# A change to a kernel

A Trainium2 kernel in Tile. Each change is traced through the code before it is run; then its result is given, and at the end why.

## The inputs

From the reference program:

~~~python
D_MODEL = 2048
BATCH = 1
SEQ = 128
DEPTH = 2
DEC_BATCH = 1
DEC_SEQ = 256
PAST_LEN = 128
GRID_W = 64
D_ATT = 1024
D_HY = 1024
D_MIX = D_ATT + D_HY
HEAD_DIM = 128
N_HEADS = D_ATT // HEAD_DIM
N_KV_HEADS = 4
GROUP = N_HEADS // N_KV_HEADS
D_KV = N_KV_HEADS * HEAD_DIM
Q_BLOCK = 128
ROPE_THETA = 10000.0
ROPE_PAIRS_AXIS = HEAD_DIM // 4
SHORT_CONV = 3
POS_BANDS = 16
POS_EMB = 1 + 2 * POS_BANDS
FILT_HID = 64
DECAY_TARGET = 1e-2
FAST_DECAY_PCT = 0.3
SLOW_DECAY_PCT = 1.5
DECAY_SHIFT = 0.05
EPS = 1e-6
SPLIT_Q = D_ATT
SPLIT_K = SPLIT_Q + D_KV
SPLIT_V = SPLIT_K + D_KV
SPLIT_GA = SPLIT_V + D_ATT
SPLIT_HY = SPLIT_GA + 3 * D_HY
D_IN = SPLIT_HY + D_HY
kernel_name = "hymba_attn_hyena_prefix_dit_step"
_drawn_inputs = setup_inputs
def setup_inputs(seed: int = 0) -> dict:
    key = jax.random.key(seed)
    ks = jax.random.split(key, 26)
    def nrm(k, shape, s):
        return jax.random.normal(k, shape, jnp.float32) * s
    return {
        "x_prompt": nrm(ks[0], (BATCH, SEQ, D_MODEL), 1.0),
        "x_sample": nrm(ks[1], (DEC_BATCH, DEC_SEQ, D_MODEL), 1.0),
        "cache_k": nrm(ks[2], (DEC_BATCH, DEPTH, PAST_LEN, N_KV_HEADS, HEAD_DIM), 1.0),
        "cache_v": nrm(ks[3], (DEC_BATCH, DEPTH, PAST_LEN, N_KV_HEADS, HEAD_DIM), 1.0),
        "c": nrm(ks[4], (DEC_BATCH, D_MODEL), 1.0),
        "c_ctx": nrm(ks[5], (D_MODEL,), 1.0),
        "norm_g": 1.0 + nrm(ks[6], (DEPTH, D_MODEL), 0.1),
        "w_ada": nrm(ks[7], (DEPTH, D_MODEL, 3 * D_MODEL), 0.02),
        "b_ada": nrm(ks[8], (DEPTH, 3 * D_MODEL), 0.01),
        "w_in": nrm(ks[9], (DEPTH, D_MODEL, D_IN), D_MODEL ** -0.5),
        "q_norm_g": 1.0 + nrm(ks[10], (DEPTH, HEAD_DIM), 0.1),
        "k_norm_g": 1.0 + nrm(ks[11], (DEPTH, HEAD_DIM), 0.1),
        "conv_w": nrm(ks[12], (DEPTH, SHORT_CONV, 3 * D_HY), 0.5),
        "conv_b": nrm(ks[13], (DEPTH, 3 * D_HY), 0.02),
        "filt_w1": nrm(ks[14], (DEPTH, POS_EMB, FILT_HID), POS_EMB ** -0.5),
        "filt_b1": nrm(ks[15], (DEPTH, FILT_HID), 0.02),
        "filt_w2": nrm(ks[16], (DEPTH, FILT_HID, FILT_HID), FILT_HID ** -0.5),
        "filt_b2": nrm(ks[17], (DEPTH, FILT_HID), 0.02),
        "filt_w3": nrm(ks[18], (DEPTH, FILT_HID, 2 * D_HY), 0.02),
        "filt_freq": 1.0 + nrm(ks[19], (DEPTH, FILT_HID), 0.1),
        "hy_bias": nrm(ks[20], (DEPTH, D_HY), 0.1),
        "w_out": nrm(ks[21], (DEPTH, D_MIX, D_MODEL), D_MIX ** -0.5),
        "final_norm_g": 1.0 + nrm(ks[22], (D_MODEL,), 0.1),
    }
def setup_inputs(seed=0):
    import zlib
    import numpy as np
    out = dict(_drawn_inputs(seed))
    spreads = {}
    factors = {'cache_k': 3.094,
     'b_ada': 4.805,
     'q_norm_g': 8.0,
     'conv_b': 5.052,
     'filt_b1': 4.094,
     'filt_b2': 3.885}
    for name, (base, spread) in spreads.items():
        noise = np.random.default_rng([zlib.crc32(name.encode()), seed]).standard_normal(out[name].shape)
        drawn = base * np.exp(spread * noise) if base else spread * noise
        out[name] = __import__('jax').numpy.asarray(drawn.astype(out[name].dtype))
    for name, factor in factors.items():
        out[name] = (out[name] * factor).astype(out[name].dtype)
    return out
~~~

## The kernel

This version passes the check below.

~~~python
import math
from contextlib import ExitStack
import numpy as np
import concourse.bass as bass
import concourse.tile as tile
from concourse import mybir
from concourse._compat import with_exitstack
F32 = mybir.dt.float32
F32R = mybir.dt.float32r
AF = mybir.ActivationFunctionType
ALU = mybir.AluOpType
AX = mybir.AxisListType
PSUM = bass.MemoryType.PSUM
DRAM = bass.MemoryType.DRAM
D = 2048
KT = 16
LAT = 256
CTX = 128
T = LAT + CTX
HD = 128
EPS = 1e-6
SCALE = 1.0 / math.sqrt(HD)
GRID_W = 64
NL = 2
RAWB = 7
HIB = 4
LOB = 3
PAB = 1
HOW = 'PDPDDDPDDDGGDDDD'
SQ = 3
MAINB = 4
AH = 2
START = 'aaaaaaaaaaaaaaaaakaaaaqaaaakaaqaakaaqakq'
AB = 1
AB0 = 1
FIN = 0
EB = 0.8
W0, W1, W2, W3, W4 = 6, 8, 4, 24, 0
R_Q = [0, 0, 0, 0, 2, 2, 4, 5]
R_X0 = [5, 6] * 4
R_X1 = [5, 6] * 2 + [5] + [4, 4, 4, 3] + [2, 1, 0, 0, 1, 2, 2]
R_G = [2, 1, 1, 0, 0, 1, 3, 4, 4, 6, 6, 6, 6, 6, 5, 0]
R_O = [3] + [5] * 14 + [0]
R_1 = [0] * 12 + [4] * 21 + [1] * 14 + [6] * 5 + [0] * 20
P_0 = [1] * 6 + [0] * 19 + [1] * 6 + [0] * 33
GAP_L, GAP_P = (0, 1, 3, 7, 8, 9, 11, 12), (5, 6)
P_1 = [0] * 72
BUD = 2.0
V_C, V_BADA, V_NG, V_FG, V_CONV, V_QK, V_F = 0, 32, 128, 160, 176, 368, 624
V_W = 627
C_FL, C_IL, C_FC, C_IC, C_RC, C_RS, C_ID, C_TN = 0, 512, 768, 1024, 1280, 1408, 1664, 1792
C_W = 1795
INV2PI = 1.0 / (2.0 * math.pi)
MAGIC = 12582912.0
PI_A = 6.28125
PI_B = float(np.float32(2.0 * math.pi - 6.28125))
PI_B = float(np.frombuffer((np.frombuffer(np.float32(PI_B).tobytes(), np.uint32) & np.uint32(0xFFFFF000)).tobytes(), np.float32)[0])
PI_C = float(np.float32(2.0 * math.pi - 6.28125 - PI_B))
PI_CLAMP = 3.1415925
@with_exitstack
def step_kernel(ctx, tc, xT, vec, cst, delta, zfeat, fw, ada, wb, wc, wo, ck, cv, qk1, yT, nk, nv):
    nc = tc.nc
    pool = lambda name, bufs, **k: ctx.enter_context(tc.tile_pool(name=name, bufs=bufs, **k))
    one = pool("one", 1)
    hip = pool("hip", HIB)
    lop = pool("lop", LOB)
    tp = pool("tp", 3)
    xp = pool("xp", 3)
    sm = pool("sm", 4)
    accs_p = pool("accs_p", PAB)
    accp = pool("accp", 8, space=PSUM)
    adap = accp
    bgp = accp
    dram = pool("dram", 1, space=DRAM)
    XM = one.tile([128, KT, T], F32, name="XM")
    class Quarters:
        def __init__(self, name):
            self.name, self.t = name, [None] * 4
        def buffer(self, j):
            return hpool.tile([128, 1536], F32, name=f"{self.name}{j}b", tag=f"{self.name}{j}")[:, 0:1024]
        def __getitem__(self, key):
            p, kt, c = key
            j = kt // 4
            if self.t[j] is None:
                self.t[j] = hpool.tile([128, 4, T], F32R, name=f"{self.name}{j}", tag=f"{self.name}{j}")
            return self.t[j][p, kt % 4, c]
    pool("gapp", 1).tile([128, 8], F32, name="gap")
    hpool = pool("hpool", 1)
    hh, hl = Quarters("hh"), Quarters("hl")
    C = one.tile([128, C_W], F32, name="C")
    V = one.tile([128, V_W], F32, name="V")
    P1 = one.tile([128, 3072], F32, name="P1")
    P2 = one.tile([128, 4096], F32, name="P2")
    P3 = one.tile([128, 3072], F32, name="P3")
    P4 = one.tile([128, 2560], F32, name="P4")
    acc2 = one.tile([128, T], F32, name="acc2")
    rs = acc2
    scT = one.tile([128, KT, 32], F32, name="scT")
    ones = one.tile([128, 128], F32, name="ones")
    eps = one.tile([128, 1], F32, name="eps")
    mod = [one.tile([128, 48, 2], F32, name=f"mod{l}") for l in range(NL)]
    asc = [one.tile([128, KT, 2], F32, name=f"asc{l}") for l in range(NL)]
    Hd = [[dram.tile([128, 6, 512], F32, name=f"Hd{l}{h}") for h in range(2)] for l in range(NL)]
    x1d = dram.tile([KT, 128, T], F32, name="x1d")
    ident = C[:, C_ID:C_ID + 128]
    FL = C[:, C_FL:C_FL + 512].rearrange("p (s e f) -> p s e f", s=2, e=2)
    ILe = C[:, C_IL:C_IL + 256].rearrange("p (s t) -> p s t", s=2)
    FC = C[:, C_FC:C_FC + 256].rearrange("p (s f) -> p s f", s=2)
    IC = C[:, C_IC:C_IC + 256].rearrange("p (s t) -> p s t", s=2)
    ROPC = C[:, C_RC:C_RC + 128].rearrange("p (m i) -> p m i", m=2)
    ROPS = C[:, C_RS:C_RS + 256].rearrange("p (m d) -> p m d", m=2)
    BADA = V[:, V_BADA:V_BADA + 96].rearrange("p (l f) -> p l f", l=2)
    NG = V[:, V_NG:V_NG + 32].rearrange("p (l f) -> p l f", l=2)
    FG = V[:, V_FG:V_FG + 16]
    CONV = V[:, V_CONV:V_CONV + 192].rearrange("p (l f k) -> p l f k", l=2, k=4)
    QKG = V[:, V_QK:V_QK + 256].rearrange("p (s d) -> p s d", s=2)
    mm = nc.tensor.matmul
    SEG = ((0, LAT, 0), (LAT, T, 1))
    def bg_bank():
        return bgp.tile([128, 512], F32, name="bgb", tag="bk")
    def tt():
        return tp.tile([128, 512], F32, name="tt", tag="tt")
    units = []
    state = {"load": 0, "step": 0, "main": 0, "ada": 0, "owe": 0, "pe": 0}
    held = {"main": 0}
    free = [one.tile([128, 1024], F32, name=f"raw{n}") for n in range(RAWB)]
    hbuf = []
    class Unit:
        def __init__(self, src, kind, **kw):
            self.src, self.kind, self.kw = src, kind, kw
            self.raw, self.nxt, self.dq, self.pe = [None, None], None, 0, 0
            self.mid, self.of, self.inter, self.done = False, None, [], False
            self.lim = [0, 0]
            self.hi, self.lo = [None, None], [None, None]
    def fetch(u, h, of=None):
        u.raw[h] = free.pop(0)
        if of:
            u.of = of
            held[of] += 1
        nc.sync.dma_start(out=u.raw[h], in_=u.src[:, h * 1024:(h + 1) * 1024])
    def release(u, h):
        if u.of == "spare":
            spare.append(u.raw[h])
        elif u.of == "early" and u.lim[h]:
            hbuf.append((u.raw[h], u.lim[h]))
        else:
            free.append(u.raw[h])
        if u.of == "main":
            held["main"] -= 1
    def load_start():
        while state["load"] < 2 * len(units):
            i, h = divmod(state["load"], 2)
            u = units[i]
            ok = [n for n, (_, lim) in enumerate(hbuf) if i <= lim]
            if ok:
                u.of = "early"
                u.raw[h], u.lim[h] = hbuf.pop(ok[0])
                nc.sync.dma_start(out=u.raw[h], in_=u.src[:, h * 1024:(h + 1) * 1024])
            elif free:
                fetch(u, h)
            else:
                break
            if h == 1 and 4 <= i < 8:
                x_load(i - 4)
            state["load"] += 1
    def load_main():
        load_start()
        if state["load"] == 2 * len(units):
            while free and held["main"] < MAINB and state["main"] < 2 * len(mains):
                i, h = divmod(state["main"], 2)
                fetch(mains[i], h, "main")
                state["main"] += 1
    def load_ada(n, p):
        state["pe"] += p
        if state["pe"] and by_pe and len(free) > 1:
            state["pe"] -= 1
            u = by_pe.pop(0)
            for h in range(2):
                fetch(u, h)
            on_pe.append(u)
        while by_dve and len(vq) < n and free:
            i, h = divmod(state["ada"], 2)
            u = by_dve[0]
            fetch(u, h)
            ada_acc(u, h)
            state["ada"] += 1
            if h == 1:
                by_dve.pop(0)
    def split_hi(u, h):
        if u is None or u.kind == "ada" or u.hi[h] is not None:
            return
        if u.raw[h] is None:
            load_main()
        u.hi[h] = hip.tile([128, 1024], F32R, name="hi", tag="hi")
        nc.scalar.copy(u.hi[h], u.raw[h])
    def split_lo(u, h):
        if u is None or u.kind == "ada" or u.lo[h] is not None:
            return
        u.lo[h] = lop.tile([128, 1024], F32R, name="lo", tag="lo")
        nc.vector.tensor_tensor(u.lo[h], u.raw[h], u.hi[h].bitcast(F32), ALU.subtract)
        release(u, h)
    def split(u, h):
        split_hi(u, h)
        split_lo(u, h)
    bg = []
    urgent = []
    fins = []
    def add(fn, cost, after=0):
        bg.append((state["step"] + after, cost, fn))
    def run_urgent():
        now = [x for x in urgent if x[0] <= state["step"]]
        urgent[:] = [x for x in urgent if x[0] > state["step"]]
        for _, fn in now:
            fn()
    def run_fins():
        while fins and fins[0][0] <= state["step"]:
            fins.pop(0)[1]()
    def run_bg(budget):
        run_fins()
        run_urgent()
        run_hq()
        while bg and budget > 0 and bg[0][0] <= state["step"]:
            _, cost, fn = bg.pop(0)
            fn()
            budget -= cost
    def drain_bg():
        while fins:
            fins.pop(0)[1]()
        while urgent:
            urgent.sort(key=lambda x: x[0])
            urgent.pop(0)[1]()
        while bg:
            bg.pop(0)[2]()
    ada_bank = {}
    def ada_mm(u):
        l, ch, kc = u.kw["l"], u.kw["ch"], u.kw["kc"]
        if kc == 0:
            ada_bank[0] = adap.tile([128, 512], F32, name="adab", tag="bk")
        part = ada_bank[0]
        u.done = True
        for t in range(4):
            mm(part[32 * t:32 * t + 32, :], scT[:, kc * 4 + t, :], u.raw[t // 2][:, (t % 2) * 512:(t % 2 + 1) * 512],
               start=(kc == 0), stop=(kc == 3))
        for h in range(2):
            release(u, h)
        if kc == 3:
            v = ((1, 3), (1, 7)).index((l, ch)) if u.of == "spare" else -1
            sb = tt() if v < 0 else accs_p.tile([128, 512], F32, name=f"pa{v}", tag=f"pa{v}")
            nc.scalar.copy(sb, part)
            (fins if FIN else urgent).append((state["step"] + 1, lambda: ada_fin(l, ch, sb)))
    def ada_fin(l, ch, sb):
        if True:
            tb = bg_bank()
            for f in range(4):
                nc.tensor.transpose(tb[:, f * 128:(f + 1) * 128], sb[:, f * 128:(f + 1) * 128], ident)
            red = sm.tile([128, 4, 2], F32, name="red", tag="red")
            nc.vector.tensor_reduce(
                out=red, in_=tb.rearrange("p (f t w) -> p f w t", f=4, t=4)[:, :, 0:2, :], op=ALU.add, axis=AX.X)
            f0 = ch * 4
            nc.vector.tensor_tensor(mod[l][:, f0:f0 + 4, :], red,
                                    BADA[:, l, f0:f0 + 4].unsqueeze(2).to_broadcast([128, 4, 2]), ALU.add)
            if 4 <= ch < 8:
                scale_gain(l, f0)
            if l == 0 and ch < 8:
                ready(ch % 4)
    got, hq = [0] * 4, []
    def ready(j):
        got[j] += 1
        if got[j] == 3:
            for n, ks in enumerate(((0,), (1,), (2,), (3,)) if j < 3 else ((0, 1), (2, 3))):
                hq.append((state["step"] + n * (j < 3), j, [4 * j + k for k in ks]))
    def run_hq(j=-1):
        while hq and (hq[0][0] <= state["step"] or hq[0][1] <= j):
            make_h(0, hq.pop(0)[2])
    def have_rstd():
        rstd2()
        for j in range(4):
            ready(j)
    pacc, sums = {}, []
    def run_sums():
        while sums:
            sums.pop(0)()
    vq, by_pe, by_dve, on_pe = [], [], [], []
    def ada_acc(u, h):
        l, ch, kc = u.kw["l"], u.kw["ch"], u.kw["kc"]
        if kc == 0 and h == 0:
            pacc[0] = {"left": 32}
        st = pacc[0]
        def done():
            st["left"] -= 1
            if st["left"] % 4 == 0:
                release(u, h)
            if st["left"] == 0:
                sums.append(lambda: ada_sum(l, ch, st))
                urgent.append((state["step"] + 1, run_sums))
        def op(t, v):
            if v not in st:
                st[v] = accs_p.tile([128, 512], F32, name=f"pa{v}", tag=f"pa{v}")
            acc = st[v]
            w = u.raw[h][:, t * 512:(t + 1) * 512]
            k = kc * 4 + 2 * h + t
            sc = scT[:, k, v:v + 1]
            if k == 0:
                nc.vector.tensor_scalar(acc, w, sc, None, ALU.mult)
            else:
                nc.vector.scalar_tensor_tensor(out=acc, in0=w, scalar=sc, in1=acc, op0=ALU.mult, op1=ALU.add)
            done()
        for t in range(2):
            for v in range(2):
                vq.append((kc + h + t + v == 0, lambda t=t, v=v: op(t, v)))
    def run_q(n):
        n += state["owe"]
        while n and vq and not (sums and vq[0][0]):
            vq.pop(0)[1]()
            n -= 1
        state["owe"] = min(n, 2)
    def ada_sum(l, ch, acc):
        b = bg_bank()
        for v in range(2):
            for h in range(2):
                o = 64 * v + 32 * h
                mm(b[o:o + 32, 0:256], ones[:, 0:32], acc[v][:, h * 256:(h + 1) * 256], start=True, stop=True)
        sb = tt()
        nc.scalar.copy(sb[:, 0:256], b[:, 0:256])
        urgent.append((state["step"] + 1, lambda: ada_fin2(l, ch, sb)))
    def ada_fin2(l, ch, sb):
        tb = bg_bank()
        for f in range(2):
            nc.tensor.transpose(tb[:, f * 128:(f + 1) * 128], sb[:, f * 128:(f + 1) * 128], ident)
        f0 = ch * 4
        for v in range(2):
            nc.vector.tensor_tensor(
                mod[l][:, f0:f0 + 4, v].rearrange("p (h f) -> p h f", h=2),
                tb[:, 0:256].rearrange("p (f v h w) -> p v h f w", f=2, v=2, h=2)[:, v, :, :, 0],
                BADA[:, l, f0:f0 + 4].rearrange("p (h f) -> p h f", h=2), ALU.add)
        if 4 <= ch < 8:
            scale_gain(l, f0)
    def scale_gain(l, f0):
        k0 = f0 - 16
        nc.vector.scalar_tensor_tensor(
            out=asc[l][:, k0:k0 + 4, :], in0=mod[l][:, f0:f0 + 4, :], scalar=1.0,
            in1=NG[:, l, k0:k0 + 4].unsqueeze(2).to_broadcast([128, 4, 2]), op0=ALU.add, op1=ALU.mult)
    def sumsq(kt):
        sq = tt()
        nc.scalar.activation(sq[:, :T], XM[:, kt, :], AF.Square)
        if kt == 0:
            nc.vector.tensor_copy(acc2, sq[:, :T])
        elif kt < KT - 1:
            nc.vector.tensor_tensor(acc2, acc2, sq[:, :T], ALU.add)
        else:
            rsb[1] = sq
    rsb = {}
    def rstd1():
        sq = rsb[1]
        b = bg_bank()
        for m in range(3):
            for n, a in enumerate((acc2, sq)):
                mm(b[:, m:m + 1], a[:, m * 128:(m + 1) * 128], ones[:, 0:1], start=(n == 0), stop=(n == 1))
        r = sm.tile([128, 3], F32, name="r", tag="r")
        nc.scalar.activation(r, b[:, 0:3], AF.Sqrt, bias=eps, scale=1.0 / D)
        nc.vector.reciprocal(r, r)
        dg = tt()
        for m in range(3):
            nc.vector.tensor_scalar(dg[:, m * 128:(m + 1) * 128], ident, r[:, m:m + 1], None, ALU.mult)
        rsb[1] = dg
    def rstd2():
        dg = rsb[1]
        b2 = bg_bank()
        for m in range(3):
            c = slice(m * 128, (m + 1) * 128)
            mm(b2[:, c], ones, dg[:, c], start=True, stop=True)
        nc.scalar.copy(rs, b2[:, :T])
        rsb[0] = b2
    def make_h(l, kts):
        ts = []
        for kt in kts:
            t = tt()
            ts.append(t)
            r = rsb[0] if kt < 2 else rs
            for a, b, v in SEG:
                nc.vector.scalar_tensor_tensor(out=t[:, a:b], in0=XM[:, kt, a:b], scalar=asc[l][:, kt, v:v + 1],
                                               in1=r[:, a:b], op0=ALU.mult, op1=ALU.mult)
        for kt, t in zip(kts, ts):
            for a, b, v in SEG:
                nc.scalar.activation(hh[:, kt, a:b], t[:, a:b], AF.Identity, bias=mod[l][:, kt, v:v + 1])
        for kt, t in zip(kts, ts):
            for a, b, v in SEG:
                nc.vector.scalar_tensor_tensor(out=hl[:, kt, a:b], in0=t[:, a:b], scalar=mod[l][:, kt, v:v + 1],
                                               in1=hh[:, kt, a:b].bitcast(F32), op0=ALU.add, op1=ALU.subtract)
    def split_mix(kt):
        nc.scalar.copy(hh[:, kt, :], XM[:, kt, :])
        nc.vector.tensor_tensor(hl[:, kt, :], XM[:, kt, :], hh[:, kt, :].bitcast(F32), ALU.subtract)
    def sin_of(out, x):
        k = tt()
        nc.vector.tensor_scalar(k[:, :T], x, INV2PI, MAGIC, ALU.mult, ALU.add)
        nc.vector.tensor_scalar(k[:, :T], k[:, :T], MAGIC, None, ALU.subtract)
        for c in (PI_A, PI_B, PI_C):
            nc.vector.scalar_tensor_tensor(out=x, in0=k[:, :T], scalar=-c, in1=x, op0=ALU.mult, op1=ALU.add)
        nc.vector.tensor_scalar(x, x, PI_CLAMP, -PI_CLAMP, ALU.min, ALU.max)
        nc.scalar.activation(out, x, AF.Sin)
    w3 = [hip.tile([128, 1024], F32, name=f"w3{i}", tag="hi") for i in range(2)]
    fs = lop.tile([128, 640], F32, name="fs", tag="lo")
    fz, fw1, fw2 = fs[:33, 0:T], fs[:33, 384:512], fs[:, 512:640]
    hrow = [P1[0:1, 2048:2560], P1[0:1, 1024:1536]]
    hd1, hd2, fx = P1[:, 1024:1024 + T], P1[:, 1536:1536 + T], P1[:, 2048:2048 + T]
    dl = P1[:, 0:1024]
    win = P2[:, 0:3072].rearrange("p (t c) -> p t c", t=3)
    w3s, w3d = P3[:, 0:1024], P3[:, 1024:2048]
    def ffn(n):
        bias, fr = V[:, V_F + n:V_F + n + 1], V[:, V_F + 2:V_F + 3]
        lhsT, rhs, out = ((fw1, fz, hd1), (fw2, hd1, hd2))[n]
        b = bg_bank()
        mm(b[:, :T], lhsT, rhs, start=True, stop=True)
        nc.vector.tensor_scalar(fx, b[:, :T], bias, fr, ALU.add, ALU.mult)
        sin_of(out, fx)
    def warm(n):
        b = bg_bank()
        for _ in range(n):
            mm(b[:, 0:128], ones, ones, start=True, stop=True)
    def ffn_load():
        nc.vector.memset(fw2, 0.0)
        nc.sync.dma_start(out=fz, in_=zfeat)
        nc.sync.dma_start(out=fw1, in_=fw[0:33, 0:128])
        for l in range(NL):
            nc.sync.dma_start(out=fw2[64 * l:64 * l + 64, 64 * l:64 * l + 64],
                              in_=fw[33 + 64 * l:33 + 64 * l + 64, 0:64])
    def load_hrow(l, hf):
        nc.gpsimd.dma_start(out=hrow[l], in_=fw[289:290, (2 * l + hf) * 512:(2 * l + hf + 1) * 512])
    def filt_prep():
        for l in range(NL):
            load_hrow(l, 0)
        for t in range(3):
            nc.scalar.activation(win[:, t, :], dl, AF.Exp, scale=C[:, C_TN + t:C_TN + t + 1])
        nc.vector.tensor_tensor(w3s, w3[0], w3[1], ALU.add)
        nc.vector.tensor_tensor(w3d, w3[0], w3[1], ALU.subtract)
        for t in range(3):
            nc.vector.tensor_scalar(win[:, t, :], win[:, t, :], 0.05, None, ALU.add)
    pieces = [[P1[:, 0:512], P1[:, 512:1024], P1[:, 2560:3072], P2[:, 3072:3584], P2[:, 3584:4096], P3[:, 2048:2560]],
              [P3[:, 2560:3072]] + [P4[:, 512 * i:512 * (i + 1)] for i in range(5)]]
    def filt_h(hf, t, s):
        bs = [bg_bank() for _ in range(NL)]
        w = w3s if s == 0 else w3d
        c = slice(hf * 512, (hf + 1) * 512)
        for l in range(NL):
            pr = slice(64 * l, 64 * l + 64)
            mm(bs[l], hd2[pr, t * 128:(t + 1) * 128], w[pr, c], start=True, stop=True)
        for l in range(NL):
            dst = pieces[l][t * 2 + s]
            nc.vector.tensor_tensor(dst, bs[l], win[:, t, c], ALU.mult)
            if s == 0 and t != 1:
                nc.vector.tensor_tensor(dst[0:1, :], dst[0:1, :], hrow[l], ALU.add)
                if t == 2 and hf == 0:
                    load_hrow(l, 1)
    def filt_H(l, hf, s):
        bs = [bg_bank() for _ in range(2)]
        o, o2 = pieces[l][s], pieces[l][2 + s]
        for e, x in enumerate((o, o2)):
            mm(bs[e], FL[:, s, e, :], x, start=True, stop=True)
        t = tt()
        nc.scalar.mul(t, bs[0], 1.0 / LAT)
        nc.vector.scalar_tensor_tensor(out=o, in0=bs[1], scalar=1.0 / LAT, in1=t, op0=ALU.mult, op1=ALU.add)
        nc.vector.scalar_tensor_tensor(out=o2, in0=bs[1], scalar=-1.0 / LAT if s == 0 else 1.0 / LAT, in1=t,
                                       op0=ALU.mult, op1=ALU.add if s == 0 else ALU.subtract)
        if hf == 0:
            spill(l, hf, s, (0, 1))
    def filt_Hc(l, hf, s):
        b = bg_bank()
        x = pieces[l][4 + s]
        mm(b, FC[:, s, :], x, start=True, stop=True)
        nc.scalar.mul(x, b, 1.0 / CTX)
        if hf == 0:
            spill(l, hf, s, (2,))
    def spill(l, hf, s, ts):
        for t in ts:
            nc.gpsimd.dma_start(out=Hd[l][hf][:, 2 * t + s, :], in_=pieces[l][t * 2 + s])
    qT = P1.rearrange("p (h t) -> p h t", h=8)
    kT = P2[:, 0:2048].rearrange("p (h t) -> p h t", h=4)
    VV = P2[:, 2048:4096].rearrange("p (t c) -> p t c", t=4)
    def tr4(src, dst):
        b = bg_bank()
        for h in range(4):
            nc.tensor.transpose(b[:, h * 128:(h + 1) * 128], src[:, h * 128:(h + 1) * 128], ident)
        nc.scalar.copy(dst, b.rearrange("p (h t) -> p h t", h=4))
    def qk_norm(l, g, m):
        isk = g == 2
        R = P4 if isk else P3
        r = R[:, m * 512:(m + 1) * 512]
        sq = tt()
        nc.scalar.activation(sq, r, AF.Square)
        ss = sm.tile([128, 4], F32, name="ss", tag="ss")
        nc.vector.tensor_reduce(out=ss, in_=sq.rearrange("p (h d) -> p h d", h=4), op=ALU.add, axis=AX.X)
        c = 1.0 if isk else 1.0 / (SCALE * SCALE)
        nc.vector.tensor_scalar(ss, ss, c / HD, c * EPS, ALU.mult, ALU.add)
        nc.scalar.activation(ss, ss, AF.Sqrt)
        nc.vector.reciprocal(ss, ss)
        r3 = r.rearrange("p (h d) -> p h d", h=4)
        for h in range(4):
            nc.scalar.mul(r3[:, h, :], r3[:, h, :], ss[:, h:h + 1])
        nc.vector.tensor_tensor(r3, r3, QKG[:, 1 if isk else 0, :].unsqueeze(1).to_broadcast([128, 4, 128]), ALU.mult)
        src = r
        if m < 2:
            o = R[:, 1536 + m * 512:1536 + (m + 1) * 512]
            sw = tt()
            o4 = o.rearrange("p (h i two) -> p h i two", h=4, two=2)
            c2 = ROPC[:, m, :].unsqueeze(1).unsqueeze(3).to_broadcast([128, 4, 64, 2])
            s2 = ROPS[:, m, :].rearrange("p (i two) -> p i two", two=2)
            r4 = r.rearrange("p (h i two) -> p h i two", h=4, two=2)
            nc.vector.tensor_tensor(o4, r4, c2, ALU.mult)
            w4 = sw.rearrange("p (h i two) -> p h i two", h=4, two=2)
            for e in range(2):
                nc.vector.tensor_tensor(w4[:, :, :, e], r4[:, :, :, 1 - e],
                                        s2[:, :, e].unsqueeze(1).to_broadcast([128, 4, 64]), ALU.mult)
            nc.vector.tensor_tensor(o, o, sw, ALU.add)
            src = o
        elif isk:
            nc.gpsimd.dma_start(out=nk[l], in_=r)
        if isk:
            c0 = m * 128 if m < 2 else 384
            dst = kT[:, :, c0:c0 + 128]
        else:
            dst = qT[:, 4 * g:4 * g + 4, m * 128:(m + 1) * 128]
        urgent.append((state["step"] + 1, lambda: tr4(src, dst)))
    def v_evac(l, m, bank):
        t = m if m < 2 else 3
        nc.scalar.copy(VV[:, t, :], bank)
        if m == 2:
            nc.gpsimd.dma_start(out=nv[l], in_=VV[:, 3, :])
    def load_cache(l):
        t = tt()
        nc.gpsimd.dma_start(out=t, in_=ck[l])
        nc.gpsimd.dma_start(out=VV[:, 2, :], in_=cv[l])
        return t
    turn = {"p": 0, "pt": 0}
    def prob():
        turn["p"] = (turn["p"] + 1) % 2
        return P4[:, turn["p"] * 384:(turn["p"] + 1) * 384]
    def probT():
        turn["pt"] = (turn["pt"] + 1) % 2
        return P4[:, 768 + turn["pt"] * 768:768 + (turn["pt"] + 1) * 768].rearrange("p (k t) -> p k t", k=3)
    def softmax(b, n, p):
        mx = sm.tile([128, 1], F32, name="mx", tag="mx")
        nc.vector.tensor_reduce(out=mx, in_=b[:, :n], op=ALU.max, axis=AX.X, negate=True)
        z = sm.tile([128, 1], F32, name="z", tag="z")
        nc.scalar.activation(p, b[:, :n], AF.Exp, bias=mx, accum_out=z)
        nc.vector.reciprocal(z, z)
        nc.scalar.mul(p, p, z)
    def att_lat(h):
        kv = h // 2
        st = {}
        def s1():
            st["p"] = []
            for qb in range(2):
                b = bg_bank()
                mm(b[:, :384], qT[:, h, qb * 128:(qb + 1) * 128], kT[:, kv, 0:384], start=True, stop=True)
                p = prob()
                softmax(b, 384, p)
                st["p"].append(p)
        def s2():
            pt = probT()
            for qb in range(2):
                b = bg_bank()
                for k in range(3):
                    nc.tensor.transpose(b[:, k * 128:(k + 1) * 128], st["p"][qb][:, k * 128:(k + 1) * 128], ident)
                nc.scalar.copy(pt[:, :, qb * 128:(qb + 1) * 128], b[:, :384].rearrange("p (k t) -> p k t", k=3))
            st["pt"] = pt
        def s3():
            b = bg_bank()
            for k in range(3):
                mm(b[:, :256], VV[:, k, kv * 128:(kv + 1) * 128], st["pt"][:, k, :], start=(k == 0), stop=(k == 2))
            nc.scalar.copy(XM[:, h, :LAT], b[:, :256])
        return s1, s2, s3
    def att_ctx(kv):
        st = {}
        def s1():
            st["p"] = []
            for i in range(2):
                b = bg_bank()
                mm(b[:, :128], qT[:, 2 * kv + i, 256:384], kT[:, kv, 384:512], start=True, stop=True)
                p = prob()
                softmax(b, 128, p[:, :128])
                st["p"].append(p)
        def s2():
            pt = probT()
            b = bg_bank()
            for i in range(2):
                nc.tensor.transpose(b[:, i * 128:(i + 1) * 128], st["p"][i][:, :128], ident)
            nc.scalar.copy(pt[:, 0, :], b[:, :256])
            st["pt"] = pt
        def s3():
            b = bg_bank()
            mm(b[:, :256], VV[:, 3, kv * 128:(kv + 1) * 128], st["pt"][:, 0, :], start=True, stop=True)
            nc.scalar.copy(XM[:, 2 * kv:2 * kv + 2, LAT:T], b[:, :256].rearrange("p (h t) -> p h t", h=2))
        return s1, s2, s3
    def queue_attention():
        items = [att_lat(h) for h in range(8)] + [att_ctx(k) for k in range(4)]
        n = len(items)
        for j in range(n + 2):
            def go(j=j):
                if j >= 2:
                    items[j - 2][2]()
                if 1 <= j <= n:
                    items[j - 1][1]()
                if j < n:
                    items[j][0]()
            add(go, 3.2, j)
    zT = P3.rearrange("p (t c) -> p t c", t=3)
    Hh = P2[:, 0:3072].rearrange("p (j c) -> p j c", j=6)
    Y = P1.rearrange("p (j c) -> p j c", j=6)
    CS = [P4[:, 512 * i:512 * (i + 1)] for i in range(4)]
    def conv(l, f, bank, out):
        w = lambda k: CONV[:, l, f, k:k + 1]
        nc.scalar.activation(out, bank[:, :T], AF.Identity, bias=w(3), scale=w(1))
        for a, b, _ in SEG:
            for k, o, i in ((0, a + 1, a), (2, a, a + 1)):
                n = b - a - 1
                nc.vector.scalar_tensor_tensor(out=out[:, o:o + n], in0=bank[:, i:i + n], scalar=w(k),
                                               in1=out[:, o:o + n], op0=ALU.mult, op1=ALU.add)
    def z_transpose(i, z):
        b = bg_bank()
        for t in range(3):
            nc.tensor.transpose(b[:, t * 128:(t + 1) * 128], z[:, t:LAT:2] if t < 2 else z[:, LAT:T], ident)
        nc.scalar.copy(zT[:, :, i * 128:(i + 1) * 128], b[:, :384].rearrange("p (t c) -> p t c", t=3))
    def load_H(l, hf):
        nc.sync.dma_start(out=Hh, in_=Hd[l][hf])
    sx = P2[:, 3072:4096].rearrange("p (j c) -> p j c", j=2)
    def cmul(k, c, s):
        y, h = Y[:, 2 * k:2 * k + 2, :], Hh[:, 2 * k:2 * k + 2, :]
        nc.vector.tensor_tensor(y, c.unsqueeze(1).to_broadcast([128, 2, 512]), h, ALU.mult)
        nc.vector.tensor_tensor(sx, s.unsqueeze(1).to_broadcast([128, 2, 512]), h, ALU.mult)
        nc.vector.tensor_tensor(y[:, 0, :], y[:, 0, :], sx[:, 1, :], ALU.subtract)
        nc.vector.tensor_tensor(y[:, 1, :], y[:, 1, :], sx[:, 0, :], ALU.add)
    def hy_fwd_ctx(hf):
        c = slice(hf * 512, (hf + 1) * 512)
        bs = [bg_bank() for _ in range(2)]
        for s in range(2):
            mm(bs[s], FC[:, s, :], zT[:, 2, c], start=True, stop=True)
        cmul(2, bs[0], bs[1])
    def hy_fwd_lat(hf):
        c = slice(hf * 512, (hf + 1) * 512)
        for s in range(2):
            bs = [bg_bank() for _ in range(2)]
            for e in range(2):
                mm(bs[e], FL[:, s, e, :], zT[:, e, c], start=True, stop=True)
            t = tt()
            nc.scalar.copy(t, bs[0])
            nc.vector.tensor_tensor(CS[2 * s], t, bs[1], ALU.add)
            if s == 0:
                nc.vector.tensor_tensor(CS[1], t, bs[1], ALU.subtract)
            else:
                nc.vector.scalar_tensor_tensor(out=CS[3], in0=t, scalar=-1.0, in1=bs[1], op0=ALU.mult, op1=ALU.add)
    def hy_mul(k):
        cmul(k, CS[k], CS[2 + k])
    def hy_fold():
        for r, op in enumerate((ALU.add, ALU.subtract)):
            nc.vector.tensor_tensor(P4[:, 1024 * r:1024 * (r + 1)], P1[:, 0:1024], P1[:, 1024:2048], op)
    def hy_inv(hf, i):
        b = bg_bank()
        c = slice(i * 128, (i + 1) * 128)
        for e in range(2):
            o = b[:, e * 128:(e + 1) * 128]
            mm(o, CS[2 * e][:, c], FL[:, 0, 1, :] if e else ILe[:, 0, :], start=True, stop=False)
            mm(o, CS[3 - 2 * e][:, c], FL[:, 1, 1, :] if e else ILe[:, 1, :], start=False, stop=True)
        for s in range(2):
            mm(b[:, LAT:T], Y[:, 4 + s, c], IC[:, s, :], start=(s == 0), stop=(s == 1))
        f = 8 + hf * 4 + i
        xl = XM[:, f, :LAT].rearrange("p (i e) -> p i e", e=2)
        nc.vector.tensor_tensor(xl, xl, b[:, :LAT].rearrange("p (e i) -> p i e", e=2), ALU.mult)
        nc.vector.tensor_tensor(XM[:, f, LAT:], XM[:, f, LAT:], b[:, LAT:T], ALU.mult)
    accs = {}
    def b_mm(u):
        l, g, kc = u.kw["l"], u.kw["g"], u.kw["kc"]
        if kc == 0:
            accs[g] = [accp.tile([128, 512], F32, name="acc", tag="bk") for _ in range(3)]
        for h in range(2):
            wh = u.hi[h].rearrange("p (k n) -> p k n", k=2)
            wl = u.lo[h].rearrange("p (k n) -> p k n", k=2)
            for m in range(3):
                for k in range(2):
                    kt = kc * 4 + h * 2 + k
                    ms = slice(m * 128, (m + 1) * 128)
                    first = kt == 0
                    last = kt == 15
                    mm(accs[g][m], hh[:, kt, ms], wh[:, k, :], start=first, stop=False)
                    mm(accs[g][m], hh[:, kt, ms], wl[:, k, :], start=False, stop=False)
                    mm(accs[g][m], hl[:, kt, ms], wh[:, k, :], start=False, stop=last)
                if u.mid and (h, m) != (1, 2):
                    run_bg(0)
                if u.inter and (h, m) in ((0, 0), (0, 2), (1, 1)):
                    ada_mm(u.inter.pop(0))
    def b_evac(u):
        l, g, kc = u.kw["l"], u.kw["g"], u.kw["kc"]
        if kc != 3:
            return
        for m in range(3):
            if g == 3:
                v_evac(l, m, accs[g][m])
            else:
                nc.scalar.copy((P4 if g == 2 else P3)[:, m * 512:(m + 1) * 512], accs[g][m])
                wait = (0, 3, 4)[m] if l == 0 and g == 2 else m
                urgent.append((state["step"] + wait, lambda m=m: qk_norm(l, g, m)))
    def a_mm(u):
        b = accp.tile([128, 512], F32, name="acc", tag="bk")
        u.bank = b
        for h in range(2):
            for k in range(8):
                kt = h * 8 + k
                wh = u.hi[h][:, k * 128:(k + 1) * 128]
                wl = u.lo[h][:, k * 128:(k + 1) * 128]
                mm(b[:, :T], wh, hh[:, kt, :], start=(kt == 0), stop=False)
                mm(b[:, :T], wh, hl[:, kt, :], start=False, stop=False)
                mm(b[:, :T], wl, hh[:, kt, :], start=False, stop=(kt == 15))
    x1c = {}
    def a_evac(u):
        l, f, b = u.kw["l"], u.kw["f"], u.bank
        if f < 8:
            s = tt()
            nc.scalar.activation(s[:, :T], b[:, :T], AF.Silu)
            nc.vector.tensor_tensor(XM[:, f, :], XM[:, f, :], s[:, :T], ALU.mult)
        elif f >= 32:
            s = tt()
            nc.scalar.activation(s[:, :T], b[:, :T], AF.Silu)
            nc.vector.tensor_tensor(XM[:, f - 24, :], XM[:, f - 24, :], s[:, :T], ALU.mult)
        else:
            i, part = (f - 8) % 8, (f - 8) // 8
            if part == 0:
                conv(l, f - 8, b, XM[:, 8 + i, :])
            elif part == 1:
                x1c[i] = xp.tile([128, T], F32, name="x1c", tag="xz")
                conv(l, f - 8, b, x1c[i])
            else:
                z = xp.tile([128, T], F32, name="z", tag="xz")
                conv(l, f - 8, b, z)
                zz = xp.tile([128, T], F32, name="zz", tag="xz")
                nc.vector.tensor_tensor(zz, z, x1c[i], ALU.mult)
                urgent.append((state["step"] + 1, lambda: z_transpose(i, zz)))
                if i % 4 == 3:
                    hf = i // 4
                    add(lambda: load_H(l, hf), 0.0, 1)
                    add(lambda: hy_fwd_lat(hf), 3.4, 2)
                    add(lambda: hy_mul(0), 2.5, 3)
                    add(lambda: hy_mul(1), 2.5, 4)
                    add(lambda: hy_fwd_ctx(hf), 2.5, 5)
                    add(lambda: hy_fold(), 2.5, 6)
                    for c in range(4):
                        add(lambda c=c: hy_inv(hf, c), 1.3, 7)
    def load_xo(u):
        l, f = u.kw["l"], u.kw["f"]
        u.xo = xp.tile([128, T], F32, name="xo", tag="xz")
        nc.gpsimd.dma_start(out=u.xo[:, :T], in_=xT[:, f, :] if l == 0 else x1d[f])
    def o_evac(u):
        l, f, b = u.kw["l"], u.kw["f"], u.bank
        for a, e, v in SEG:
            nc.vector.scalar_tensor_tensor(out=XM[:, f, a:e], in0=b[:, a:e], scalar=mod[l][:, 32 + f, v:v + 1],
                                           in1=u.xo[:, a:e], op0=ALU.mult, op1=ALU.add)
        def fill(n):
            if l == 0:
                for _ in range(n):
                    ada_mm(gap.pop(0))
        if f == 15:
            while on_pe:
                ada_mm(on_pe.pop(0))
            fill(1)
        sumsq(f)
        if f == 15:
            rstd1()
            fill(1)
        if l == 1:
            nc.scalar.mul(XM[:, f, :], XM[:, f, :], FG[:, f:f + 1])
        if f == 15:
            rstd2()
            fill(3)
        if l == 0:
            nc.gpsimd.dma_start(out=x1d[f], in_=XM[:, f, :])
    def final():
        for v, fs in ((1, (0, 1)), (1, (2, 3)), (0, (11,)), (1, (4, 5)), (0, (12,)), (1, (6, 7)), (0, (13,)),
                      (1, (8, 9)), (0, (14,)), (0, (15,)), (1, (10,))):
            for f in fs:
                (nc.vector if v else nc.gpsimd).tensor_tensor(
                    XM[:, f, :], XM[:, f, :], rsb[0][:, :T] if v else rs, ALU.mult)
            nc.sync.dma_start(out=yT[:, fs[0]:fs[-1] + 1, :], in_=XM[:, fs[0]:fs[-1] + 1, :])
    def ada_units(l, ch, how="P"):
        return [Unit(ada[l, ch, kc], "ada", l=l, ch=ch, kc=kc, how=how) for kc in range(4)]
    def k_unit(l, j):
        return Unit(wb[l, 2, j], "b", l=l, g=2, kc=j)
    def layer_units(l):
        us = []
        for g in (0, 1, 3)[1 - l:]:
            us += [Unit(wb[l, g, kc], "b", l=l, g=g, kc=kc) for kc in range(4)]
        fs = list(range(8, 16))
        for i in range(8):
            fs += [16 + i, 24 + i]
        fs += list(range(8)) + list(range(32, 40))
        us += [Unit(wc[l, f], "a", l=l, f=f) for f in fs]
        us += [Unit(wo[l, f], "o", l=l, f=f) for f in range(16)]
        return us
    def q_unit(l, j):
        return Unit(wb[l, 0, j], "b", l=l, g=0, kc=j)
    sc = [ada_units(0, 4 + j) for j in range(4)]
    sh = [ada_units(0, j) for j in range(4)]
    lists = {"a": [u for j in range(4) for u in sc[j] + sh[j]], "k": [k_unit(0, j) for j in range(4)],
             "q": [q_unit(0, j) for j in range(4)]}
    units += [lists[x].pop(0) for x in START]
    n_start = len(units) - 2
    chunks = [(0, ch) for ch in range(8, 12)] + [(1, ch) for ch in (4, 0, 5, 1, 6, 2, 7, 3)]
    chunks += [(1, ch) for ch in range(8, 12)]
    for (l, ch), how in zip(chunks, HOW):
        if how != "G":
            (by_pe if how == "P" else by_dve).extend(ada_units(l, ch, how))
    nth = [i for i, u in enumerate(units) if u.kind == "ada"]
    for j in range(4):
        for x in (hh, hl):
            hbuf.append((x.buffer(j), nth[8 * j + 7]))
    gap = ada_units(1, 3) + ada_units(1, 7)
    spare = [p[:, 1024 * i:1024 * (i + 1)] for p, n in ((P1, 3), (P2, 4), (P3, 3), (P4, 2)) for i in range(n)]
    mains = []
    for l in range(NL):
        us = ([k_unit(1, j) for j in range(4)] if l else []) + layer_units(l)
        for u, n, p in zip(us, R_1 if l else R_Q + R_X0 + R_X1 + R_G + R_O, P_1 if l else P_0):
            u.dq, u.pe = n, p
        mains += us
    stream = [u for u in units if u.kind != "ada"] + mains
    for a, b in zip(stream, stream[1:]):
        a.nxt = b
    def start():
        nc.vector.memset(scT, 0.0)
        nc.vector.memset(ones, 1.0)
        nc.vector.memset(eps, EPS)
        ffn_load()
        nc.sync.dma_start(out=V, in_=vec)
        for h in range(2):
            fetch(units[0], h)
        state["load"] = 2
        nc.scalar.activation(scT[:, :, 0:2], V[:, V_C:V_C + 32].rearrange("p (k v) -> p k v", v=2), AF.Silu)
        warm(W0)
        ffn(0)
        warm(W1)
        nc.sync.dma_start(out=C, in_=cst)
        for i in range(2):
            nc.sync.dma_start(out=w3[i], in_=fw[161:161 + 128, i * 1024:(i + 1) * 1024])
        nc.sync.dma_start(out=dl, in_=delta)
    def x_load(q):
        nc.sync.dma_start(out=XM[:, 4 * q:4 * q + 4, :], in_=xT[:, 4 * q:4 * q + 4, :])
    with tc.manual_schedule():
        start()
        at = lambda n, fn: urgent.append((n, fn))
        at(1, lambda: warm(W2))
        at(1, lambda: ffn(1))
        at(1, lambda: warm(W3))
        at(1, filt_prep)
        for i in range(4):
            at(7 + i, lambda i=i: [sumsq(k) for k in range(4 * i, 4 * i + 4)])
        at(11, rstd1)
        at(12, have_rstd)
        hs_t, H_t = [], []
        for hf in range(2):
            hs_t.append([(1.02, lambda hf=hf, t=t, s=s: filt_h(hf, t, s)) for s in (1, 0) for t in range(3)])
            H_t.append([x for s in (1, 0) for l in range(NL) for x in (
                (1.7, lambda l=l, hf=hf, s=s: filt_H(l, hf, s)), (0.86, lambda l=l, hf=hf, s=s: filt_Hc(l, hf, s)))])
        order = hs_t[0] + H_t[0][:5] + hs_t[1][:1] + H_t[0][5:7] + hs_t[1][1:2] + H_t[0][7:] + hs_t[1][2:] + H_t[1]
        for cost, fn in order:
            add(fn, cost, 2)
        for i, u in enumerate(units + mains):
            if u.done:
                continue
            load_main()
            startup = i < n_start
            u.mid = startup
            if startup and u.kind != "ada":
                for v in units[i + 1:]:
                    if v.kind != "ada":
                        break
                    u.inter.append(v)
            if startup or u.kind != "ada":
                state["step"] += 1
            if u.kind == "ada":
                def ahead(h0, h1, n):
                    for nu in units[i + 1:i + n]:
                        if nu.kind != "ada":
                            for h in range(h0, h1):
                                split(nu, h)
                            break
                if startup:
                    ahead(0, 2, AB)
                    ahead(0, 1, AB0)
                ada_mm(u)
                ahead(0, 2, AH)
                if startup:
                    run_bg(BUD)
                continue
            l = u.kw["l"]
            if u.kind == "b" and u.kw["g"] == 2:
                kc = u.kw["kc"]
                if l == 1 and kc == 0:
                    nc.gpsimd.dma_start(out=V[:, V_QK:V_QK + 256], in_=qk1)
                    make_h(l, [0])
                    make_h(l, [1])
                    make_h(l, [2, 3])
                    ada_mm(gap.pop(0))
                if kc in (1, 3) and l == 0:
                    drain_bg()
                if kc == 1 and l == 0:
                    for j in range(NL):
                        for s in range(2):
                            spill(j, 1, s, (0, 1, 2))
            if u.kind == "o" and u.kw["f"] == 0:
                split_mix(15)
            if u.kind == "o" and u.kw["f"] == SQ:
                w = sm.tile([128, 3], F32, name="r", tag="r")
                nc.scalar.activation(w[:, 0:1], eps, AF.Sqrt)
            if u.nxt is not None and u.nxt.kind == "o":
                load_xo(u.nxt)
            if u.kind == "o" and l == 0 and u.kw["f"] in GAP_L:
                v = gap[GAP_L.index(u.kw["f"]) - (2 if u.kw["f"] > GAP_P[1] else 0)]
                v.of = "spare"
                for h in range(2):
                    v.raw[h] = spare.pop(0)
                    nc.sync.dma_start(out=v.raw[h], in_=v.src[:, h * 1024:(h + 1) * 1024])
            if u.kind == "b" and u.kw["g"] == 3 and u.kw["kc"] == 0:
                cache = load_cache(l)
                add(lambda t=cache: tr4(t, kT[:, :, 256:384]), 0.5, 1)
            if startup:
                run_urgent()
            if u.kind == "b" and l == 0 and u.kw["g"] in (0, 2):
                run_hq(u.kw["kc"])
            split(u, 0)
            split(u, 1)
            near = u.nxt is not None and (not startup or u.nxt.raw[1] is not None)
            if near:
                split(u.nxt, 0)
            {"b": b_mm, "a": a_mm, "o": a_mm}[u.kind](u)
            early = u.kind == "b" and u.kw["g"] == 2 and l == 1 and u.kw["kc"] < 3
            if early:
                k0 = 4 * u.kw["kc"] + 4
                make_h(l, [k0, k0 + 1])
            if near:
                split(u.nxt, 1)
                if not startup:
                    split_hi(u.nxt.nxt, 0)
            load_main()
            if early:
                make_h(l, [k0 + 2, k0 + 3])
            if u.kind == "a" and u.kw["f"] == 39:
                drain_bg()
                for kt in range(15):
                    split_mix(kt)
            {"b": b_evac, "a": a_evac, "o": o_evac}[u.kind](u)
            if u.kind == "a" and u.kw["f"] == 8:
                queue_attention()
            if startup:
                run_bg(EB)
                continue
            if near:
                split(u.nxt.nxt, 0)
                split_hi(u.nxt.nxt, 1)
            load_main()
            run_bg(2.5)
            while on_pe:
                ada_mm(on_pe.pop(0))
            if u.kind == "o" and l == 0 and u.kw["f"] in GAP_P:
                ada_mm(gap.pop(0))
            run_q(u.dq)
            v = u.nxt
            if v is not None:
                load_ada(v.dq + (v.nxt.dq if v.nxt is not None else 0), v.pe)
        assert not (vq or by_pe or by_dve or on_pe or gap)
        drain_bg()
        final()
PERM = np.concatenate([np.arange(0, LAT, 2), np.arange(1, LAT, 2)])
def shape_constants():
    c = np.zeros((128, C_W), np.float32)
    def dft(L):
        th = math.pi * (2 * np.arange(L) + 1) / (2 * L)
        a = np.arange(L)[:, None] * th[None, :]
        return np.cos(a), np.sin(a)
    fl = np.stack(dft(LAT))[:, :, :128].reshape(2, 128, 2, 128)
    c[:, C_FL:C_FL + 512] = fl.transpose(1, 0, 2, 3).reshape(128, 512)
    c[:, C_IL:C_IL + 256] = fl[:, :, 0, :].transpose(2, 0, 1).reshape(128, 256)
    fc = np.stack(dft(CTX))
    c[:, C_FC:C_FC + 256] = fc.transpose(1, 0, 2).reshape(128, 256)
    c[:, C_IC:C_IC + 256] = fc.transpose(2, 0, 1).reshape(128, 256)
    t = np.arange(LAT)
    pairs = HD // 4
    inv = (np.float32(10000.0) ** (-np.arange(pairs, dtype=np.float32) / np.float32(pairs))).astype(np.float32)
    ang = np.concatenate([(t // GRID_W).astype(np.float32)[:, None] * inv,
                          (t % GRID_W).astype(np.float32)[:, None] * inv], axis=-1).astype(np.float64)
    s2 = np.repeat(np.sin(ang), 2, axis=1)
    s2[:, 0::2] *= -1
    c[:, C_RC:C_RC + 128] = np.cos(ang).reshape(2, 128, 64).transpose(1, 0, 2).reshape(128, 128)
    c[:, C_RS:C_RS + 256] = s2.reshape(2, 128, 128).transpose(1, 0, 2).reshape(128, 256)
    c[:, C_ID:C_ID + 128] = np.eye(128)
    tl = np.arange(LAT, dtype=np.float32) / np.float32(LAT - 1)
    tx = np.arange(CTX, dtype=np.float32) / np.float32(CTX - 1)
    c[:, C_TN:C_TN + 3] = -np.concatenate([tl[PERM], tx]).reshape(3, 128).T
    z = []
    for L, tn in ((LAT, tl), (CTX, tx)):
        w = (np.float32(2.0 * math.pi) * np.arange(L, dtype=np.float32) / np.float32(L)).astype(np.float32)
        bands = np.linspace(1e-4, 15, 16, dtype=np.float32)
        a = (w[:, None] * bands).astype(np.float32).astype(np.float64)
        z.append(np.concatenate([tn[:, None], np.cos(a), -np.sin(a)], axis=1).astype(np.float32))
    z[0] = z[0][PERM]
    zfeat = np.ascontiguousarray(np.concatenate(z).T)
    lo, hi = math.log(1e-2) / 1.5, math.log(1e-2) / 0.3
    delta = np.abs(np.linspace(lo, hi, 1024, dtype=np.float32))
    delta = np.ascontiguousarray(np.broadcast_to(delta, (128, 1024)))
    return c, zfeat, delta
def kernel(**inputs):
    import concourse.bacc as _bacc
    from concourse.bass_utils import run_bass_kernel_spmd as _run
    i = {k: np.asarray(v) for k, v in inputs.items()}
    dt = i["x_sample"].dtype
    cont = np.ascontiguousarray
    xT = cont(np.concatenate([i["x_sample"][0].T, i["x_prompt"][0].T], axis=1).reshape(KT, 128, T).transpose(1, 0, 2))
    feat = lambda a, n: a.reshape(a.shape[:-1] + (n, 128))
    vec = np.zeros((128, V_W), dt)
    vec[:, V_C:V_C + 32] = feat(np.stack([i["c"][0], i["c_ctx"]]), KT).transpose(2, 1, 0).reshape(128, 32)
    vec[:, V_BADA:V_BADA + 96] = feat(i["b_ada"], 48).transpose(2, 0, 1).reshape(128, 96)
    vec[:, V_NG:V_NG + 32] = feat(i["norm_g"], KT).transpose(2, 0, 1).reshape(128, 32)
    vec[:, V_FG:V_FG + 16] = feat(i["final_norm_g"], KT).T
    cw = np.concatenate([i["conv_w"], i["conv_b"][:, None]], axis=1)
    vec[:, V_CONV:V_CONV + 192] = feat(cw, 24).transpose(3, 0, 2, 1).reshape(128, 192)
    vec[:, V_QK:V_QK + 256] = np.stack([i["q_norm_g"][0], i["k_norm_g"][0]]).reshape(1, 256)
    for n, k in enumerate(("filt_b1", "filt_b2", "filt_freq")):
        vec[:, V_F + n] = i[k].reshape(128)
    qk1 = cont(np.broadcast_to(np.stack([i["q_norm_g"][1], i["k_norm_g"][1]]).reshape(1, 256), (128, 256)))
    fw = np.zeros((290, 2048), dt)
    fw[0:33, 0:128] = i["filt_w1"].transpose(1, 0, 2).reshape(33, 128)
    fw[33:161, 0:64] = i["filt_w2"].reshape(128, 64)
    fw[161:289] = i["filt_w3"].reshape(128, 2048)
    fw[289] = i["hy_bias"].reshape(2048)
    ada = cont(i["w_ada"].reshape(2, 4, 4, 128, 12, 512).transpose(0, 4, 1, 3, 2, 5).reshape(2, 12, 4, 128, 2048))
    wi = i["w_in"]
    wb = cont(wi[:, :, :2048].reshape(2, 4, 4, 128, 4, 512).transpose(0, 4, 1, 3, 2, 5).reshape(2, 4, 4, 128, 2048))
    wc = cont(wi[:, :, 2048:].reshape(2, KT, 128, 40, 128).transpose(0, 3, 2, 1, 4).reshape(2, 40, 128, 2048))
    wo = cont(i["w_out"].reshape(2, KT, 128, 16, 128).transpose(0, 3, 2, 1, 4).reshape(2, 16, 128, 2048))
    ck = cont(i["cache_k"][0].reshape(2, 128, 512))
    cv = cont(i["cache_v"][0].reshape(2, 128, 512))
    cst, zfeat, delta = shape_constants()
    arrs = dict(xT=xT, vec=vec, cst=cst, delta=delta, zfeat=zfeat, fw=fw, ada=ada, wb=wb, wc=wc, wo=wo, ck=ck, cv=cv, qk1=qk1)
    outs = dict(yT=(128, KT, T), nk=(2, 128, 512), nv=(2, 128, 512))
    nc = _bacc.Bacc("TRN2", target_bir_lowering=False, num_devices=1)
    args = {k: nc.dram_tensor(f"in_{k}", a.shape, mybir.dt.from_np(a.dtype), kind="ExternalInput").ap()
            for k, a in arrs.items()}
    args.update({k: nc.dram_tensor(f"out_{k}", s, F32, kind="ExternalOutput").ap() for k, s in outs.items()})
    with tile.TileContext(nc) as tc:
        step_kernel(tc, **args)
    r = _run(nc, [{f"in_{k}": a for k, a in arrs.items()}], core_ids=[0]).results[0]
    y = r["out_yT"].transpose(2, 1, 0).reshape(T, D)
    return (cont(y[LAT:]).reshape(1, 128, D), cont(y[:LAT]).reshape(1, 256, D),
            r["out_nk"].reshape(1, 2, 128, 4, 128), r["out_nv"].reshape(1, 2, 128, 4, 128))
~~~

## The check

Each version is built for the chip and then run in the instruction-level simulator with its race detector on. The run must end, and the outputs must be finite and agree with the reference within bounds. A version can fail by a data race, a semaphore race, a deadlock, NaN or inf, wrong values, a read of memory that it has not written, or a refusal by the build. The simulator fills memory that was never written with NaN and refuses most reads of bytes that still belong to an earlier tile. Tile gives a tile its slot at its first write; tiles of one tag take their slots in the order in which the code first writes them, while other ready work may be reordered; a deadlock over slots is found when the kernel is built. The race detector takes semaphore waits and drains, with what follows from them, as order. Queue order serves between TensorE's matmuls and transposes, except in the row-tile case below; on another engine it does not order a compute instruction's write after an earlier compute instruction's read, whatever the distance. It also counts as data races, when nothing orders them, two engines on one PSUM bank and 32-partition quadrant, reads included; two matmuls from different row tiles of one tiling mode into one bank and quadrant; and two Pool instructions in which different Q7 cores both read or both write the same 16 partitions, the cores being counted from each operand's start partition. A wait on an engine's compute instruction covers its earlier compute instructions. Most reads of SBUF or PSUM bytes last written under another tensor's name are refused, padding included.

## Change 1, to the kernel above

~~~diff
--- before.py
+++ after.py
@@ -26,7 +26,7 @@
 HIB = 4
 LOB = 3
 PAB = 1
-HOW = 'PDPDDDPDDDGGDDDD'
+HOW = 'PDPDDDDDDDGGDDDD'
 SQ = 3
 MAINB = 4
 AH = 2
@@ -37,12 +37,12 @@
 EB = 0.8
 W0, W1, W2, W3, W4 = 6, 8, 4, 24, 0
 R_Q = [0, 0, 0, 0, 2, 2, 4, 5]
-R_X0 = [5, 6] * 4
-R_X1 = [5, 6] * 2 + [5] + [4, 4, 4, 3] + [2, 1, 0, 0, 1, 2, 2]
-R_G = [2, 1, 1, 0, 0, 1, 3, 4, 4, 6, 6, 6, 6, 6, 5, 0]
-R_O = [3] + [5] * 14 + [0]
+R_X0 = [6] * 8
+R_X1 = [6] * 4 + [6] + [5, 5, 5, 5] + [4, 3, 2, 1, 1, 2, 2]
+R_G = [2, 2, 2, 1, 1, 2, 4, 5, 6, 6, 6, 6, 6, 6, 5, 0]
+R_O = [4] + [6] * 14 + [0]
 R_1 = [0] * 12 + [4] * 21 + [1] * 14 + [6] * 5 + [0] * 20
-P_0 = [1] * 6 + [0] * 19 + [1] * 6 + [0] * 33
+P_0 = [1] * 8 + [0] * 56
 GAP_L, GAP_P = (0, 1, 3, 7, 8, 9, 11, 12), (5, 6)
 P_1 = [0] * 72
 BUD = 2.0
~~~

### Trace

1. Hunk 1 turns `HOW[6]` from P to D. Hunk 2 raises the `u.dq` rates (`vq` ops traced per unit). Hunk 3 changes `P_0`, the `u.pe` fetches. Touched: `by_pe`, `by_dve`, `vq`, `sums`, the `free` raw buffers, tags `pa0`/`pa1` (bufs 1), `bk`, `tt`, `mod`, `asc`. No shape or engine changes.

2. `chunks` indices: 0-3 = (0,8..11), 4 = (1,4), 5 = (1,0), 6 = (1,5), 7 = (1,1), 8 = (1,6), 9 = (1,2), 10-11 = G, 12-15 = (1,8..11). Chunk (1,5) moves to `ada_acc`/`ada_fin2`; `scale_gain` still fires under `if 4 <= ch < 8`. `by_pe` now holds (0,8), (0,10): 8 units. `by_dve` holds 12 chunks of 32 ops.

3. PE count. Old `P_0` sums to 12 for 12 units, new to 8 for 8. Layer-0 mains: g=1,3 give 8 b, plus 40 a and 16 o = 64 = 8+56. `load_ada(..., v.pe)` takes `u.nxt`; start-up units `continue` before it. START has 32 a, 4 k, 4 q = 40, `n_start` = 38. Index 39 (q3) is not start-up and has `nxt` = mains[0], so all 8 credits land. `state["pe"]` carries over when `len(free) > 1` fails, one fetch per call, with over 120 later calls. `by_pe` empties.

4. Rate lengths: 8+8+16+16+16 = 64 (R_X1: 4+1+4+7). R_1: 12+21+14+5+20 = 72 = 4+12+40+16.

5. Layer-0 budget. Old: R_Q 13, R_X0 44, R_X1 22+5+15+8 = 50, R_G 49, R_O 73; total 229 against 7 chunks = 224, slack 5. New: 13, 48, 24+6+20+15 = 65, R_G 2+2+2+1+1+2+4+5+36+5 = 60, R_O 4+84 = 88; total 274 against 8 chunks = 256, slack 18. R_1 = 84+14+30 = 128 = 4 chunks exactly.

6. Do `sums` stalls lose ops? `run_q` stops on `sums and vq[0][0]`, and `owe` keeps at most 2. Cumulative new budget: 13, then 19, 25, 31, 37 after f=8..11. At chunk end 32 with `n` = 6: 1 op runs, 5 remain, 2 are owed, 3 lost. Worst loss per boundary is 5+2-2 = 5 with full `owe`, typically 0-3. Seven inner boundaries at about 2 each cost about 14, inside 18. The boundary near 128 falls around the 1-2 rates and loses little. The margin is positive but thin.

7. Starvation? `load_ada` fetches while `len(vq) < n and free`, `n` = next two rates, 12 ops = 3 halves. RAWB is 7, mains hold at most 4, leaving 3. A half gives 4 ops, so 6 per unit needs 1.5 halves per unit; `release` frees on `left % 4 == 0`. The first 8 units compete with two-buffer PE fetches, released in `ada_mm` the next unit, where rates are only 0-5. A deferred PE fetch runs later, far before o f=0 reads `mod[0][:, 40:44]`.

8. Deadlines. (0,9), (0,11) feed `mod[l][:, 32 + f]` at o f=4 and f=12, cumulative 186+: closed by 64. `make_h(1,[0])` at k0 needs (1,4), (1,0), done by op 128. After k kc=0, kt 4-7 need (1,5), (1,1): 192. After kc=1, kt 8-11 need (1,6), (1,2): op 256 plus `run_sums` and `ada_fin2`. Unit o15 and k0 call `run_bg` for those two stages, before `make_h(l, [8, 9])` at k1. Finishing by o14 suffices, and step 6 gives that.

9. If ops are left over, `owe` supplies only 2 more over the zero-rate units; a late (1,2) would give a read of unwritten `mod[1]`, and leftovers would trip `assert not (vq or ...)`. At the end of layer 0, `n` of 12 prefetches (1,8) ops; surplus layer-0 budget runs them early, giving layer 1 slack on its exact 128. That eases the assert.

10. Tags `pa0`/`pa1`, one slot each. Gap chunk (1,3) takes `pa0` at kc=3: GAP_P runs kc 0,1 at f=5,6, `fill(1)` twice at f=15 reaches kc=3, after the `dq` = 6 units. A (1,8) started early would hold `pa0` across o15, and `nc.scalar.copy(sb, part)` would wait for its release, which needs layer-1 ops behind `make_h` reading (1,3): a deadlock. It requires total losses under 18, which step 6 estimates. Exact count: done 13,19,25,31,32(owe 2),40,46,52,58 | 64,70,76,82,88,93,96(lose 0, owe 2),103,108,112,115,117,118,119,121,123 | 125,127,128(owe 1),130,131,133,137,142,148,154,160,166,172,178,183,183 | 187,192(owe 1),199,205,211,217,223,224(owe 2, lose 3),232,238,244,250,256 at o12. At 64 and 160 the chunk ends exactly, no loss. o13 and o14 have 12 ops left.

11. Do those start (1,8)? At o11, `load_ada` has `n` = 12, `vq` 6: it fetches (1,8) halves from `free`. At o13 `run_bg` clears `sums`, `run_q(6)` runs (1,8) ops and first writes new `pa0`, `pa1` tiles. Correction to step 9: this is harmful. Starvation would need 12+ further lost ops to avoid it; step 7 shows supply roughly matches.

12. The (1,8) `pa0` is released only after `ada_sum` in layer 1, which needs (1,8)'s remaining VectorE ops; these follow `make_h(1,[12,13])`, which needs `mod[1]` from `ada_fin(1,3,sb)`, where `sb` waits for that single `pa0` slot. The cycle is fixed at build. Forecast: slot deadlock; only heavy starvation would avert it.

Verdict before the run: it deadlocks (chance of passing: 30 in 100).

### Result

The version deadlocked.

~~~text
DeadlockException: Deadlock detected!
Tile pa0_6622 (needed by I-6623, InstTensorCopy from kernel.py::249) is waiting for a slot of tag 'pa0' (without tag= or offset=, a tile's tag is its name) of pool 'accs_p' (bufs=1); all of that tag's slots are held by pa0_6456.
If the tiles on a line above must be live at the same time, raise bufs= for their tag or give some of them another tag.
  line 1044, in kernel: with tile.TileContext(nc) as tc:
~~~

## Trying a fix

Steps 10 to 12 found this: `pa0_6622`, needed by copy I-6623, is chunk (1,3)'s `sb`; `pa0_6456`, likely chunk (1,8)'s accumulator, holds the one `pa0` slot. The repair tried keeps (1,8) unfetched while `gap` is non-empty, whatever surplus the raised rates leave.

~~~diff
--- before.py
+++ after.py
@@ -179,5 +179,5 @@
                 fetch(u, h)
             on_pe.append(u)
-        while by_dve and len(vq) < n and free:
+        while by_dve and len(vq) < n and free and not (gap and by_dve[0].kw["l"] * by_dve[0].kw["ch"] >= 8):
             i, h = divmod(state["ada"], 2)
             u = by_dve[0]
~~~

Layer 0's eight D chunks reach 256 ops at o12, so their slots are free before (1,3) copies at o15. Chunks (1,8) to (1,11) start after `gap` empties, and `R_1` supplies exactly their 128 ops; up to 2 owed ops only add to it. No space is added. The risk is a miscount that trips the assert, or another slot cycle behind the moved chunk (1,5); both look small. Chance of passing: 87 in 100.

The patched version passed the check.

The run confirms that holding (1,8) back until `gap` is empty breaks the cycle, and that no other slot cycle or assert follows. The hand counts were not tested, and the patched version was not run on a chip. The patch cures the fault for the check. It gives up the 12 early ops of (1,8) at o13 and o14. By the same hand count, zeroing those two `R_O` entries would also keep (1,8) from starting before o15; that was not run.

## Why change 1 failed

The rule comes from the message: two tiles of a one-slot tag cannot be live together, and with `PAB = 1` each tag of `accs_p` has one slot. In the passing kernel only the budget kept them apart: 231 ops less 7 lost at chunk boundaries is 224 = 7 chunks, ending at o14 (hand count, not run), so nothing was left over to start chunk (1,8) before o15. The message names the waiting and the holding tile but not their chunks; that the holder belongs to (1,8) follows from the count and from the pass of a patch that only holds back chunks (1,8) to (1,11). The wait becomes a deadlock because the holder's last uses come behind work that needs the waiting tile.

On a chip. The build stops while the instructions are being ordered, so no program exists and nothing reaches a chip.

The trace in hindsight. Steps 10 to 12 decided it, and the running count of step 10 holds on recount.

Step 5 is false on the old rates: "R_G 49", "total 229", "slack 5". The values are 51, 231 and 7. Step 6's "about 14" lost ops is 6 by the exact count. Step 9's "giving layer 1 slack" treated the early start as a help; step 11 corrected it. Step 1 speaks of a hunk 3, but the diff has two hunks, and `P_0` is in the second. Its "No shape or engine changes" is false for the engine: the products of chunk (1,5) move from TensorE (`ada_mm`) to VectorE (`ada_acc`). Step 7 is false that o f=0 reads `mod[0][:, 40:44]`: it reads column 32, and columns 40 to 43 are read at f=8 to 11. The verdict of step 12 rests on none of these.

The deadlock and the pass of the patched version settle the doubt about starvation: supply was enough for chunk (1,8) to start and hold `pa0`. In the patched version the leftover case of step 9 did not arise, since `assert not (vq or ...)` did not fire.

To carry over. When the rates that drain a work queue are raised, count where the surplus goes as well as whether the deadlines are met: work started early can take a one-slot tag and hold it across another user of that tag on which its own completion depends.
